# A change to a kernel

A Trainium2 kernel in raw Bass. Each change is traced through the code before it is run; then its result is given, and at the end why.

## The inputs

From the reference program:

~~~python
D_MODEL = 1024
BATCH = 1
SEQ = 512
DEPTH = 2
N_EVEN = (DEPTH + 1) // 2
N_ODD = DEPTH // 2
HGRN_HEADS = 4
HGRN_DK = 128
HGRN_DV = 128
HGRN_QK_WIDTH = HGRN_HEADS * HGRN_DK
HGRN_V_WIDTH = HGRN_HEADS * HGRN_DV
HGRN_CHUNK = 32
S5_WIDTH = D_MODEL // 2
S5_GROUP = 16
S5_GROUPS = S5_WIDTH // S5_GROUP
S5_STATE = 64
EVEN_PROJ = 2 * HGRN_QK_WIDTH + 2 * HGRN_V_WIDTH + S5_WIDTH
EVEN_MIX = HGRN_V_WIDTH + S5_WIDTH
GDN_HEADS = 8
GDN_DK = 128
GDN_DV = 128
GDN_QK = GDN_HEADS * GDN_DK
GDN_V = GDN_HEADS * GDN_DV
GDN_CONV = 4
GDN_CHUNK = 64
ODD_PROJ = 2 * GDN_QK + 2 * GDN_V + 2 * GDN_HEADS
PEER_HEADS = 8
PEER_NKEYS = 128
PEER_EXPERTS = PEER_NKEYS * PEER_NKEYS
PEER_DKEY = 256
PEER_DHALF = PEER_DKEY // 2
PEER_TOPK = 16
PEER_BLOCK = 128
RMS_EPS = 1e-6
L2_EPS = 1e-6
kernel_name = 'hybrid_hgrn2_s5_gdn_peer'
~~~

The reference program's inputs, by name, type and shape:

~~~text
x: float32 [1, 512, 1024]
norm_mix_w: float32 [2, 1024]
norm_ffn_w: float32 [2, 1024]
norm_out_w: float32 [1024]
ev_in_w: float32 [1, 1024, 2560]
ev_out_w: float32 [1, 1024, 1024]
hgrn_lb: float32 [2, 512]
hgrn_gn_w: float32 [1, 128]
s5_a_re: float32 [1, 32, 64]
s5_a_im: float32 [1, 32, 64]
s5_log_dt: float32 [1, 32]
s5_b_re: float32 [1, 32, 64, 16]
s5_b_im: float32 [1, 32, 64, 16]
s5_c_re: float32 [1, 32, 16, 64]
s5_c_im: float32 [1, 32, 16, 64]
s5_d: float32 [1, 32, 16]
s5_glu_w: float32 [1, 512, 512]
od_in_w: float32 [1, 1024, 4112]
od_out_w: float32 [1, 1024, 1024]
gdn_conv_w: float32 [1, 4, 3072]
gdn_a_log: float32 [1, 8]
gdn_dt_bias: float32 [1, 8]
gdn_gn_w: float32 [1, 128]
peer_wq: float32 [2, 1024, 2048]
peer_sub_keys: float32 [2, 2, 128, 128]
peer_u: float32 [2, 16384, 1024]
peer_v: float32 [2, 16384, 1024]
~~~

## The kernel

This version passes the check below. Parts that the changes do not touch are left out, as marked.

~~~python
import math
from contextlib import ExitStack
import concourse.bass as bass
from concourse import mybir
F32 = mybir.dt.float32
I32 = mybir.dt.int32
U32 = mybir.dt.uint32
ALU = mybir.AluOpType
ACT = mybir.ActivationFunctionType
AX = mybir.AxisListType
P = 128
D = 1024
T = 512
DC = D // P
TT = T // P
# ... lines 16 to 18 left out
ST = 16
GH = 8
PH = 8
NK = 128
# ... lines 23 to 32 left out
NS = 8
NS_LONG = 15
PAIRS = 4
HEADS = PH * TT
GT = 2 * P
ROUNDS = 2 * HEADS
ROUTE_SLOT = 9
# ... lines 40 to 52 left out
    def link(self, ins):
        self.k += 1
        ins.then_inc(self.sem, 1)
        self.eng.wait_ge(self.sem, self.base + self.k)
QUERY_AT = {1: (226, 242, 265, 270, 201, 210, 219, 235), 2: (482, 498, 521, 526, 477, 487, 492, 531)}
def query_at(gi, q):
# ... lines 59 to 65 stand in the diff
    return gi in QUERY_AT and q >= 4
def head_in_at(g, hd):
# ... lines 68 to 78 left out
def mixed_at(g):
    return state_at(g, ST) + 2
def first_at(m):
    return (264, 524)[m]
def spread(part):
    raw, at, by, rest, slots = SPREAD[part]
    def slot(t):
# ... lines 86 to 92 stand in the diff
    return back_at(m, p - 1) + 7 if p else first_at(m) + 11 + 6 * m
def z_at(m, c):
# ... lines 95 to 102 left out
    return 3 if p else 2.5
def out_at(gi):
# ... lines 105 to 111 stand in the diff
    _held = _uses.setdefault(slot_of(_i), [])
    SLOT_BEFORE[_i] = _held[-1] if _held else None
# ... lines 114 to 126 left out
def g_slot(g):
    return spread("even") if g else None
def weight_order():
    todo = []
# ... lines 131 to 142 left out
    for m in range(2):
        for p in range(4):
            for i in range(6):
                todo.append((spread(m)(front_at(m, p) + front_step(p) * i), 1, "m_mm", (4 * m + p) * 6 + i,
                             44 + 8 * (i // 2) + 2 * p + i % 2))
    todo.sort()
    return todo
WROUND = [int(x[0] // TOPK) for x in weight_order()]
# ... lines 151 to 157 stand in the diff
                todo += [(query_at(gi, q) + 1.5, "q", gi, q), (query_at(gi, q) + 4.5, "sc", gi, q)]
    for t in range(1, 2 * TT):
        todo += [(rows_at(t, i), "x", t, i) for i in range(8)]
    for t in range(2 * TT):
        todo += [(finish_at(t, i), "hy", t, i) for i in range(3)]
# ... lines 163 to 172 left out
class Paced:
    def __init__(self, start, steps, slot=None, first=0):
        self.start, self.steps, self.slot = start, steps, slot or (lambda t: t)
        self.due = self.slot(start + first)
    def upto(self, now):
        while self.due <= now:
            step = next(self.steps, None)
            self.due = math.inf if step is None else self.slot(self.start + step)
def trunk(nc, xT, wall, glu_w, s5_b, s5_bt, s5_c, small, uv_tab, out):
    ctx = ExitStack()
    with ctx:
# ... lines 184 to 192 left out
        mean_d = sb("mean_d", [P, P])
# ... lines 194 to 203 left out
        ps = [xps[i // 2][:, i % 2, :] for i in range(4)]
        ps += [ctx.enter_context(nc.psum_tensor(f"ps{i}", [P, T], F32)) for i in range(4, 8)]
        def region(at, *shape):
            n = 1
            for x in shape:
                n *= x
            assert at + n <= ARENA, (at, n)
            v = arena[:, at:at + n]
            if len(shape) == 2:
                return v.rearrange("p (a b) -> p a b", a=shape[0])
            if len(shape) == 3:
                return v.rearrange("p (a b c) -> p a b c", a=shape[0], b=shape[1])
            return v
# ... lines 217 to 219 left out
        norm_w = small_in("norm_w").rearrange("p (n k) -> p n k", k=DC)
# ... lines 221 to 224 left out
        eps_col = cols[:, 0:1]
        tab_c, tab_s = region(28160, ST, P), region(30208, ST, P)
        bw, baw = region(32256, 2, 4, P), region(33280, 2, 4, P)
        uT = region(34304, 4, GT)
        mixh = region(35328, HG, GT)
        turn_x, turn_y, turn_b = (region(36352 + GT * i, GT) for i in range(3))
        sg = region(36352, 4, GT)
# ... lines 232 to 235 left out
        bT, abT = region(18432, 2, 4, P), region(19456, 2, 4, P)
        tab_t = region(20480, 2, ST * 64)
        prod = [region(22528 + T * i, ST, 32) for i in range(4)]
        bmask = region(24576, P)
        place4 = region(42248, 4, 32)
# ... lines 241 to 247 stand in the diff
        turn_back = cols[:, 512:544].rearrange("p (s w) -> p s w", w=2)
        x_last = cols[:, 544:576].rearrange("p (s w) -> p s w", w=2)
# ... lines 250 to 286 left out
        sc = region(0, PH + 2, 2 * NK)
# ... lines 288 to 290 left out
        xn = region(7680, DC, GT)
# ... lines 292 to 302 left out
        hm = region(26112, DC, GT)
# ... lines 304 to 323 left out
        trt, nrt = rt[:, 0:GT], rt[:, GT:T]
# ... lines 325 to 331 left out
        def heads2(x):
            return x.rearrange("p (e t) -> p e t", e=2)
        def tiles4(x):
            return x.rearrange("p (j x) -> p j x", j=4)
        def tl(j):
            return slice(P * j, P * j + P)
        def own_tokens(gi):
            return slice(GT * (gi % 2), GT * (gi % 2) + GT)
# ... lines 340 to 378 left out
        arrived = [sem(f"arrived{i}") for i in range(NS_LONG)]
# ... lines 380 to 384 left out
        def _(sp):
            sp.dma_start(consts[:, :], small).then_inc(s["small_loaded"], 16)
            sp.dma_start(h[:, :, own_tokens(0)], xT[:, :, own_tokens(0)]).then_inc(x_loaded[0], 16)
# ... lines 388 to 397 left out
            sp.dma_start(h[:, :, own_tokens(1)], xT[:, :, own_tokens(1)]).then_inc(x_loaded[1], 16)
            sp.dma_start(glu_w2[0], glu_w).then_inc(s["glu_loaded"], 16)
# ... lines 400 to 414 left out
            for r in range(ROUNDS + 1):
# ... lines 416 to 426 left out
                if r == 7:
                    sp.wait_ge(s["e_mm"], 40)
                    sp.dma_start(glu_w2[1], glu_w).then_inc(s["glu_loaded"], 16)
# ... lines 430 to 441 left out
        def _(pool):
            own = Chain(pool, s["pool_own"])
# ... lines 444 to 459 left out
            def gather(g, k):
                at = g * TOPK + k
# ... lines 462 to 468 stand in the diff
                    pool.wait_ge(s["v_free"], SLOT_BEFORE[at] // 2 * 2 + 2)
                pool.indirect_dma_start(
# ... lines 471 to 473 left out
            for r in range(ROUNDS):
                if r == 14:
                    row = zT[:, 0, 0:P].bitcast(I32)
                    col = zT[:, 0, P:2 * P].bitcast(I32)
                    pool.wait_ge(s["xn_ready"], 2)
                    pool.iota(row, [[0, P]], base=0, channel_multiplier=1)
                    pool.iota(col, [[1, P]], base=0, channel_multiplier=0).then_inc(s["const_pool"], 1)
                for k in range(TOPK):
# ... lines 482 to 500 stand in the diff
                    pe.wait_ge(w_arrived[n % NSLOT], 16 * (n // NSLOT + 1))
                for k in range(4 * half, 4 * half + 4):
# ... lines 503 to 510 left out
            def query(gi, q, c):
                if c == 0:
                    side_free(("q", gi, q))
                    pe.wait_ge(s["xn_ready"], gi + 1)
                for half in range(2):
                    weights("q_mm", QUERY_N[gi, q] * 2 + c, half, side[:, GT * c:GT * c + GT],
                            [xn[:, k, :] for k in range(DC)])
            def scores(gi, q):
                side_free(("sc", gi, q))
                for j in range(4):
                    mm = pe.matmul(side[:, tl(j)], pq[:, j % 2, tl(j // 2)], keys[:, gi // 2, j % 2, :],
# ... lines 522 to 528 stand in the diff
                    if k % 4 == 3:
                        mm.then_inc(s["rows_mm"], 1)
# ... lines 531 to 535 left out
            def to_rows(t, i):
                side_free(("x", t, i))
                pe.wait_ge(s["xn_ready"], t // 2 + 1)
# ... lines 539 to 552 left out
                                   stop=True, skip_group_check=True)
                mm.then_inc(s["ids_mm"], 1)
# ... lines 555 to 560 stand in the diff
                    for j in range(2):
                        c = (block_of(2 * b + j) + 2 * half) % 4
                        mm = pe.matmul(ps[4 + half][32 * c:32 * c + 32, :], wdiag[:, b % PAIRS, j, :],
                                       pair_row(at + j, 1)[:, T * half:T * half + T],
                                       start=(g % PH == 0 and b % 4 == 0), stop=False, skip_group_check=True)
# ... lines 566 to 610 left out
            def u_rows(g):
                for i in range(4):
                    yield proj_at(g, ("u", i)) - proj_at(g, ("u", 0))
                    if i == 0:
                        pe.wait_ge(s["hm_ready"], 2 * g + 1)
                    if g == 0 and i:
                        pe.wait_ge(s["u_ready"], i)
                    if g and i == 0:
                        pe.wait_ge(s["rows_done"], 10)
                    if g and i >= 2:
                        pe.wait_ge(s["u_ready"], 4 + i - 1)
                    proj(g, ("u", i), 0, u_bank(g, i))
                    yield proj_at(g, ("u", i)) - proj_at(g, ("u", 0)) + 1.5
                    if i == 0:
                        pe.wait_ge(s["hm_ready"], 2 * g + 2)
                    proj(g, ("u", i), 1, u_bank(g, i))
            def pair_weights():
                pe.wait_ge(s["ab_ready"], 1)
                for i in range(2):
                    for q in range(4):
                        mm = pe.transpose(ps[(2, 7)[i]][:, tl(q)], abT[:, i, q, :], ident[:, :])
                    mm.then_inc(s["ab_tr"], 1)
                for q in range(4):
                    for i in range(2):
                        mm = pe.matmul(ps[3][:, tl(q)], bT[:, i, q, :],
                                       cw[:, i, 4 * q:4 * q + 4, :].rearrange("p a b -> p (a b)"),
                                       start=(q + i == 0), stop=(i == 1), skip_group_check=True)
                mm.then_inc(s["k0_mm"], 1)
                yield 0
# ... lines 640 to 698 left out
            def head_in(g, hd):
                n = 4 * g + hd
                b0, b1 = head_banks(g, hd)
                for j in range(4):
                    yield 3 * j
                    if j == 0 and g == 0 and hd >= 2:
                        pe.wait_ge(s["mixh_ready"], n - 1)
                    if j == 0 and g:
                        if hd:
                            pe.wait_ge(s["mixh_ready"], n)
                        else:
                            pe.wait_ge(s["u_ready"], 8)
# ... lines 711 to 756 left out
            def first_rows(t, part, chunks):
                banks = ((ps[6], ps[1]), (ps[2], ps[4]))[t]
                for c in chunks:
                    if part[0] == 0:
                        pe.wait_ge(s["first_w"], 16 * (4 if c < 4 else DC))
                    for k in part:
                        mm = pe.matmul(banks[c // 4][:, tl(c % 4)], first_w[c][:, k, :], mix[0][k][:, tl(t)],
                                       start=(c % 4 == 0 and k == 0), stop=(k == DC - 1), skip_group_check=True)
# ... lines 765 to 783 stand in the diff
            def first_scores(hd):
                side_free(("sc", 0, -1 - hd))
                for j in range(2):
# ... lines 787 to 792 stand in the diff
                for hd in range(2):
                    for c in range(2):
                        if hd + c:
                            yield 0.5 * (2 * hd + c)
                        n, at = WSLOT["q_mm", 2 * hd + c], GT * c + P * hd
                        for k in range(DC):
                            mm = pe.matmul(side[:, at:at + P], wring[:, n % NSLOT, k, :], xn[:, k, tl(1)],
                                           start=(k == 0), stop=(k == DC - 1), skip_group_check=True)
                        mm.then_inc(s["q_mm"], 1)
                yield 3
                side_free(("sc", 0, 0))
                for j in range(4):
                    mm = pe.matmul(side[:, tl(j)], pq[:, j % 2, tl(j // 2)], keys[:, 0, j % 2, :], start=(j == 0),
                                   stop=(j == 3), skip_group_check=True)
                mm.then_inc(s["side_mm"], 1)
            def rows_ahead():
                pe.wait_ge(s["u_ready"], 4)
                pe.wait_ge(s["mixh_ready"], 2)
                first_rows(0, (0, 1), range(4))
                yield 6
                pe.wait_ge(s["mixh_ready"], 3)
                first_rows(0, (2,), range(4))
                first_rows(0, (0, 1), range(4, DC))
# ... lines 816 to 845 stand in the diff
                for n in range(4):
                    o = ps[2 + n // 2][:, GT * (n % 2):GT * (n % 2) + GT]
                    for k in range(4):
                        mm = pe.matmul(o, glu_w2[1][:, k, P * n:P * n + P], uT[:, k, :], start=(k == 0), stop=(k == 3),
                                       skip_group_check=True)
                    if n % 2:
                        mm.then_inc(s["s5_glu"], 1)
                        if n == 1:
                            yield 1
            def gates_in(m):
                yield 10.5
                pe.wait_ge(s["tile_normed"], m + 1)
                if m:
                    pe.wait_ge(s["xn_ready"], 3)
# ... lines 860 to 1044 left out
            def out_rows(gi):
                z = out_step(gi)
                if gi >= 2:
# ... lines 1048 to 1054 stand in the diff
                    if c % 2 == 0 and c >= 4:
                        pe.wait_ge(s["out_added"], 4 * gi + c // 2 - 1)
# ... lines 1057 to 1059 left out
                for i in range(4):
                    yield 8 * z + 1 + i
                    pe.wait_ge(s["hsq_ready"], 4 * gi + i + 1)
                    for e in range(2):
                        mm = pe.matmul(ps[2][:, 0:GT], mean_d[:, :], hsq[gi - 1][i][:, GT * e:GT * e + GT],
# ... lines 1065 to 1075 stand in the diff
            paced += [Paced(back_at(m, p), back(m, p), spread(m)) for m in range(2) for p in range(4)]
            paced += [Paced(front_at(m, p), front(m, p), spread(m)) for m in range(2) for p in range(4)]
            paced += [Paced(out_at(gi), out_rows(gi), out_slot(gi)) for gi in range(1, 4)]
            for x in range(-360, 0):
# ... lines 1080 to 1103 stand in the diff
            for r in range(ROUNDS + 1):
                for x in range(2 * TOPK):
# ... lines 1106 to 1127 left out
        def _(act):
            own = Chain(act, s["act_own"])
            def squares(g):
                act.wait_ge(x_loaded[g], 16)
                for i in range(2):
                    act.activation((halves, halves1)[g][:, 4 * i:4 * i + 4, :], h[:, 4 * i:4 * i + 4, own_tokens(g)],
                                   ACT.Square).then_inc(s["sq_ready"], 1)
# ... lines 1135 to 1148 stand in the diff
            act.wait_ge(s["masks_built"], 1)
            squares(0)
            act.wait_ge(s["s5_theta"], 2)
            act.activation(cols[:, 32:48], cols[:, 32:48], ACT.Exp).then_inc(s["s5_trig_exp"], 1)
            act.activation(cols[:, 4:12], cols[:, 4:12], ACT.Exp).then_inc(s["s5_trig_exp"], 1)
# ... lines 1154 to 1158 left out
            def mark(ins):
                own.k += 1
                ins.then_inc(own.sem, 1)
            def settled():
                act.wait_ge(own.sem, own.base + own.k)
# ... lines 1164 to 1166 left out
            def scores(gi, q):
                act.wait_ge(s["side_mm"], SIDE_MM["sc", gi, q])
                if kept_apart(gi, q):
                    act.wait_ge(s["ids_ready"], 2 * PH * gi - PH + q + 1)
                elif q > 1:
                    act.wait_ge(s["ids_ready"], 2 * PH * gi + q - 1)
                elif gi:
                    act.wait_ge(s["ids_ready"], 2 * PH * (gi - 1) + PH + q + 1)
# ... lines 1175 to 1184 left out
            def to_rows(t, i):
                act.wait_ge(s["side_mm"], SIDE_MM["x", t, i])
                act.wait_ge(s["dot_done"], PH * TOPK * t - TOPK + 8 * (i // 4) + 7 + i // 2 % 2)
                act.activation(xrep[:, i // 2, T * (i % 2):T * (i % 2) + T], side[:, :],
                               ACT.Copy).then_inc(s["side_done"], 1)
            def soft(g):
                act.wait_ge(s["soft_in"], g + 1)
                act.activation(soft_e, sel_v, ACT.Exp, bias=soft_m, accum_out=soft_s).then_inc(s["soft_exp"], 1)
            def gelus(g, b):
# ... lines 1194 to 1203 left out
                for n in two:
                    m = act.activation(wdiag[:, b % PAIRS, n % 2, :], wdiag[:, b % PAIRS, n % 2, :], ACT.Copy,
                                       scale=gate[g % 2][:, n:n + 1])
                m.then_inc(s["w_ready"], 1)
            def y_rows(t):
                act.wait_ge(s["v_free"], (t + 1) * PH * TOPK)
# ... lines 1210 to 1216 left out
            def finish_last(i):
# ... lines 1218 to 1224 left out
                else:
                    act.wait_ge(s["tile_normed"], TT)
                    root = trt[:, tl(t % 2)]
                    own.link(act.activation(root, ps[1][:, 0:P], ACT.Ln, bias=eps_col))
                    act.activation(root, root, ACT.Exp, scale=-0.5).then_inc(s["tile_root"], 1)
            def finish(t, i):
# ... lines 1231 to 1238 left out
                else:
# ... lines 1240 to 1242 left out
                    root = trt[:, tl(t % 2)]
                    act.activation(root, side[:, 0:P], ACT.Ln, bias=eps_col).then_inc(s["side_done"], 1)
                    act.wait_ge(s["side_done"], SIDE["hy", t, i] + 1)
                    act.activation(root, root, ACT.Exp, scale=-0.5).then_inc(s["tile_root"], 1)
            def decay_rate():
                act.activation(na, small_in("ab")[:, 0:GH], ACT.Exp).then_inc(s["s5_trig_exp"], 1)
            def u_rows(g):
                for i in range(4):
                    yield proj_at(g, ("u", i)) - proj_at(g, ("u", 0)) + 3
                    act.wait_ge(s["e_mm"], PROJ_N[g, ("u", i)] + 1)
                    act.activation(uT[:, i, :], u_bank(g, i), ACT.Copy).then_inc(s["u_ready"], 1)
            def pair_weights():
                for i in range(2):
                    act.wait_ge(s["ab_tr"], i + 1)
                    act.activation(baw[:, i], ps[(2, 7)[i]][:, :].rearrange("p (q t) -> p q t", q=4),
                                   ACT.Copy).then_inc(s["baw_ready"], 1)
                yield 0
            def head_in(g, hd):
# ... lines 1261 to 1264 left out
                act.wait_ge(s["e_mm"], PROJ_N[g, (hd, 0)] + 1)
                act.activation(head_kd(g, hd), b0[:, lo], ACT.Sigmoid).then_inc(s["hg_f"], 1)
# ... lines 1267 to 1269 left out
                act.activation(head_key(g, hd), head_kd(g, hd), ACT.Identity, scale=noml[:, hd:hd + 1],
                               bias=oml[:, hd:hd + 1])
                act.activation(head_cum(g, hd), head_kd(g, hd), ACT.Ln, scale=oml[:, hd:hd + 1],
                               bias=lbv[:, hd:hd + 1]).then_inc(s["hg_ln"], 1)
                yield 6.5
                act.wait_ge(s["e_mm"], PROJ_N[g, (hd, 1)] + 1)
                act.activation(head_q(g, hd), b1[:, lo], ACT.Silu).then_inc(s["hg_q"], 1)
                yield 9.5
                act.wait_ge(s["e_mm"], PROJ_N[g, (hd, 2)] + 1)
                act.activation(head_v(g, hd), b0[:, lo], ACT.Copy).then_inc(s["hg_v"], 1)
                yield 12.5
                act.wait_ge(s["e_mm"], PROJ_N[g, (hd, 3)] + 1)
                act.activation(head_gate(g, hd), b1[:, lo], ACT.Silu).then_inc(s["hg_g"], 1)
            def head(g, hd):
# ... lines 1284 to 1290 left out
                act.activation(head_ke(g, hd), cum, ACT.Exp, scale=-1.0).then_inc(s["hg_exp"], 1)
                act.activation(kd, kd, ACT.Exp)
                act.activation(totH[:, hd, :], cum.rearrange("p (c l) -> p c l", l=HC)[:, :, HC - 1],
                               ACT.Exp).then_inc(s["hg_exp"], 1)
# ... lines 1295 to 1303 left out
                root = head_ke(g, hd)
                own.link(act.activation(root, b1[:, lo], ACT.Ln, bias=eps_col))
                act.activation(root, root, ACT.Exp, scale=-0.5).then_inc(s["hg_root"], 1)
            def first_glu():
                act.wait_ge(s["s5_ysum"], 3)
                act.activation(uT[:, 0:3, :], uT[:, 0:3, :], ACT.Gelu).then_inc(s["s5_gelu"], 1)
# ... lines 1310 to 1329 stand in the diff
                act.activation(pq[:, :, 0:P], side[:, :].rearrange("p (c t) -> p c t", c=2)[:, :, 0:P],
                               ACT.Copy).then_inc(s["side_done"], 1)
            def first_scores(hd):
                act.wait_ge(s["side_mm"], SIDE_MM["sc", 0, -1 - hd])
                act.activation(sc[:, hd, :], side[:, 0:GT], ACT.Copy).then_inc(s["side_done"], 1)
            def two_heads():
                act.wait_ge(s["q_mm"], 4)
                act.activation(pq, side[:, :].rearrange("p (c t) -> p c t", c=2), ACT.Copy).then_inc(s["side_done"], 1)
                yield 1.5
                act.wait_ge(s["side_mm"], SIDE_MM["sc", 0, 0])
                act.activation(sc[:, 2:4, :], side[:, :].rearrange("p (g k) -> p g k", g=2),
                               ACT.Copy).then_inc(s["side_done"], 1)
            def glu(g):
                act.wait_ge(s["s5_ysum"], 8)
                act.activation(uT, uT, ACT.Gelu).then_inc(s["s5_gelu"], 1)
                for i in range(2):
                    yield 2.5 + i
                    act.wait_ge(s["s5_glu"], 2 * g + i + 1)
                    act.activation(sg[:, 2 * i:2 * i + 2, :], heads2(ps[2 + i][:, :]),
                                   ACT.Sigmoid).then_inc(s["s5_sig"], 1)
            def gates_in(m):
                yield 14.5
                act.wait_ge(s["ba_mm"], m + 1)
                act.activation(beta_c, ps[2][:, 0:32].rearrange("p (t x) -> p t x", t=2)[:, :, 0:GH],
                               ACT.Sigmoid).then_inc(s["beta_ready"], 1)
# ... lines 1355 to 1357 left out
                act.activation(gt1, gt1, ACT.Ln, bias=ones[:, 0:1]).then_inc(s["a_ln"], 1)
# ... lines 1359 to 1363 left out
                act.activation(kbe_c, both[:, 0], ACT.Exp).then_inc(s["cols_exp"], 1)
                yield 20.5
                act.wait_ge(s["scale_cols"], m + 1)
                act.activation(tail_c, tail_c, ACT.Exp).then_inc(s["tail_exp"], 1)
            def front(m, p):
                n, step = 4 * m + p, front_step(p)
                for i in range(3):
# ... lines 1371 to 1383 left out
                    for e in range(2):
                        mm = act.activation(heads2(conv[i])[:, e, :], src[:, e, :], ACT.Copy,
                                            scale=conv_w[:, GH * i + 2 * p + e, 3:4])
# ... lines 1387 to 1398 left out
                    act.activation(raw[i][:, 0:T], raw[i][:, 0:T], ACT.Exp, scale=-0.5).then_inc(s["l2_root"], 1)
            def z_in(m):
                for i in range(4):
# ... lines 1402 to 1410 left out
                    act.activation(dst, heads2(ps[z_banks(m)[i]][:, :]), ACT.Silu).then_inc(s["z_done"], 1)
            def back(m, p):
# ... lines 1413 to 1419 left out
                act.activation(qdT, ps[1][:, :], ACT.Exp).then_inc(s["gq_exp"], 1)
# ... lines 1421 to 1423 left out
                for j in range(4):
                    mm = act.activation(lmT[:, tl(j)], ps[1][:, tl(j)], ACT.Relu, scale=-1.0,
                                        bias=dec_c[:, j % 2, hd[j]:hd[j] + 1])
                own.link(mm)
                act.activation(lmT, lmT, ACT.Exp, scale=-1.0).then_inc(s["lm_exp"], 1)
# ... lines 1429 to 1435 left out
                for j in range(4):
                    mm = act.activation(ktail[:, tl(j)], ps[1][:, tl(j)], ACT.Copy,
                                        scale=tail_c[:, j % 2, hd[j]:hd[j] + 1])
# ... lines 1439 to 1441 left out
                for j in range(4):
                    mm = act.activation(vb[:, tl(j)], ps[0][:, tl(j)], ACT.Copy,
                                        scale=beta_c[:, j % 2, hd[j]:hd[j] + 1])
# ... lines 1445 to 1464 left out
                act.activation(kbT, ps[3][:, :], ACT.Copy, scale=-1.0).then_inc(s["kc_ready"], 1)
                for t in range(2):
# ... lines 1467 to 1469 left out
                    act.activation(vnew, heads2(ps[2][:, 0:GT]), ACT.Copy).then_inc(s["vn_ready"], 1)
# ... lines 1471 to 1477 left out
                act.activation(xs, xs, ACT.Exp, scale=-0.5).then_inc(s["g_root"], 1)
            def out_rows(gi):
                z = out_step(gi)
                for i in range(4):
                    yield 2 * z * i + z + 3
                    act.wait_ge(s["out_added"], 4 * gi + i + 1)
                    act.activation(heads2(hsq[gi - 1][i]), h[:, 2 * i:2 * i + 2, own_tokens(gi)],
                                   ACT.Square).then_inc(s["hsq_ready"], 1)
                yield 8 * z + 5.5
                act.preload_act_table_set(ROOT_SET)
                act.wait_ge(s["hsum"], gi + 2)
# ... lines 1489 to 1498 stand in the diff
            paced += [Paced(front_at(m, p), front(m, p), spread(m)) for m in range(2) for p in range(4)]
            paced += [Paced(out_at(gi), out_rows(gi), out_slot(gi)) for gi in range(1, 4)]
# ... lines 1501 to 1507 stand in the diff
                first_tokens(i)
            soft(0)
            first_query(1)
# ... lines 1511 to 1517 stand in the diff
            for r in range(ROUNDS + 1):
                done = r // PH - 1 if r % PH == 0 and r else None
# ... lines 1520 to 1543 left out
        def _(dve):
            own = Chain(dve, s["dve_own"])
# ... lines 1546 to 1562 left out
            def norm_apply(n, root, src, dst, ks):
                for k in ks:
                    m = stt(dst[:, k, :], src[:, k, :], norm_w[:, n, k:k + 1], root, ALU.mult, ALU.mult)
                return m
# ... lines 1567 to 1604 left out
            def mixer_in(g):
                dve.wait_ge(s["root_ready"], g + 1)
# ... lines 1607 to 1613 stand in the diff
                    pc, psn = cols[:, 96 + 32 * m:112 + 32 * m], cols[:, 112 + 32 * m:128 + 32 * m]
# ... lines 1615 to 1695 left out
            def states(g):
                def total(q):
                    dve.wait_ge(s["s5_y"], ST * g + 4 * q + 4)
                    stt(by_pairs(q), by_pairs(q), small_in("s5_d")[:, q:q + 1], heads2(ps[3][:, 0:GT]), ALU.mult,
                        ALU.add).then_inc(s["s5_ysum"], 1)
                for st in range(ST):
# ... lines 1702 to 1716 left out
                    tt(zy, bu, sin, ALU.mult).then_inc(s["s5_xy"], 1)
                    yield at + 0.5
                    dve.wait_ge(s["s5_xy"], n + 1)
# ... lines 1720 to 1735 left out
                    if g and st >= 2:
                        dve.wait_ge(s["s5_y"], ST + st // 2 * 2)
# ... lines 1738 to 1752 left out
            def head(g, hd):
# ... lines 1754 to 1793 left out
                mark(stt(key, b0[:, 0:GT], gn_col[:, 0:1], ke, ALU.mult, ALU.mult))
                settled()
# ... lines 1796 to 1820 stand in the diff
            def settled():
                dve.wait_ge(own.sem, own.base + own.k)
            def route(g):
                keyed = score_rows(g // PH, g % PH).rearrange("p (c k) -> p c k", c=2)
                dve.wait_ge(s["side_done"], SIDE["sc", g // (2 * PH), {0: -1, 1: -2, PH: 0, PH + 1: 0}.get(g, g % PH)] + 1)
# ... lines 1826 to 1913 left out
            def tile_done(t):
                yield 10
                dve.wait_ge(s["tile_root"], t + 1)
                if t < TT:
                    m, n, root, src, dst = t // 2, 2, trt, h[:, :, own_tokens(t // 2)], hm
                    if m:
                        dve.wait_ge(s["z_mm"], 8)
                else:
                    n, root, src, dst = 4, trt[:, tl(t % 2)], h[:, :, tl(t % TT)], ysq
# ... lines 1923 to 2011 left out
            def back(m, p):
# ... lines 2013 to 2051 left out
                if m:
# ... lines 2053 to 2055 left out
                    tt(z, heads2(xs), z, ALU.mult).then_inc(s["mix1_ready"], 1)
# ... lines 2057 to 2059 left out
            def z_in(m):
                for i in range(4):
# ... lines 2062 to 2065 left out
                    tt(z, z, heads2(z_gate[i % 2]), ALU.mult).then_inc(s["mix1_ready"], 1)
            def out_rows(gi):
                z = out_step(gi)
                for i in range(4):
# ... lines 2070 to 2072 left out
                    tt(x, x, heads2(ps[i % 2][:, :]), ALU.add).then_inc(s["out_added"], 1)
                yield 8 * z + 6.5
                dve.wait_ge(s["h_root"], gi + 2)
                dve.wait_ge(s["out_added"], 4 * gi + 4)
# ... lines 2077 to 2081 left out
                mm.then_inc(s["xn_ready"], 1)
# ... lines 2083 to 2089 left out
            paced = [Paced(state_at(g, 0), states(g), g_slot(g)) for g in range(2)]
# ... lines 2091 to 2096 left out
            paced += [Paced(z_at(m, 0), z_in(m), spread(m)) for m in range(1)]
            paced += [Paced(back_at(m, p), back(m, p), spread(m)) for m in range(2) for p in range(4)]
            paced += [Paced(front_at(m, p), front(m, p), spread(m)) for m in range(2) for p in range(4)]
            paced += [Paced(out_at(gi), out_rows(gi), out_slot(gi)) for gi in range(1, 4)]
# ... lines 2101 to 2112 stand in the diff
            for r in range(ROUNDS + 1):
# ... lines 2114 to 2130 stand in the diff
                    for part in paced:
                        part.upto(TOPK * r + k + 0.5)
# ... lines 2133 to 2189 left out
~~~

## The check

Each version is built for the chip and then run in the instruction-level simulator with its race detector on. The run must end, and the outputs must be finite and agree with the reference within bounds. A version can fail by a data race, a semaphore race, a deadlock, NaN or inf, wrong values, a read of memory that it has not written, or a refusal by the build. The simulator fills memory that was never written with NaN and refuses most reads of bytes that still belong to an earlier tile. The race detector takes semaphore waits and drains, with what follows from them, as order. Queue order serves between TensorE's matmuls and transposes, except in the row-tile case below; on another engine it does not order a compute instruction's write after an earlier compute instruction's read, whatever the distance. It also counts as data races, when nothing orders them, two engines on one PSUM bank and 32-partition quadrant, reads included; two matmuls from different row tiles of one tiling mode into one bank and quadrant; and two Pool instructions in which different Q7 cores both read or both write the same 16 partitions, the cores being counted from each operand's start partition. A wait on an engine's compute instruction covers its earlier compute instructions. Most reads of SBUF or PSUM bytes last written under another tensor's name are refused, padding included.

## Change 1, to the kernel above

~~~diff
--- before.py
+++ after.py
@@ -59,7 +59,7 @@
     if gi in QUERY_AT:
         return QUERY_AT[gi][q]
     r = (-2, 14, 30, 46)[gi] + q
-    return 16 * r + (8 if r == 0 else 9 if r % 8 == 0 and r > 0 else 2)
+    return 16 * r + (12 if r == 0 else 9 if r % 8 == 0 and r > 0 else 2)
 QUERIES = sorted(((gi, q) for gi in range(4) for q in range(PH)), key=lambda x: query_at(*x))
 QUERY_N = {x: n for n, x in enumerate(QUERIES)}
 def kept_apart(gi, q):
@@ -86,7 +86,7 @@
         now = at + (t - raw) * by
         return now if now < rest else now + slots
     return slot
-SPREAD = {"even": (1, 8, 1.05, math.inf, 0), 0: (264, 264, 1.02, 380, 8), 1: (524, 524, 1.03, 637, 8)}
+SPREAD = {"even": (1, 11, 1.04, math.inf, 0), 0: (264, 264, 1.02, 380, 8), 1: (524, 524, 1.03, 637, 8)}
 def back_at(m, p):
     return first_at(m) + 32 + 6 * m + 34 * p
 def front_at(m, p):
@@ -105,7 +105,7 @@
     return (0, 126, z_at(0, DC) + 2, back_at(1, 3) + 34)[gi]
 LONG_FROM = 47 * TOPK
 def slot_of(at):
-    return at % NS if at < LONG_FROM else (at - LONG_FROM) % NS_LONG
+    return (at + 2) % NS if at < LONG_FROM else (at - LONG_FROM + 2) % NS_LONG
 SLOT_BEFORE, SLOT_USE = {}, {}
 _uses = {}
 for _i in range(ROUNDS * TOPK):
@@ -151,7 +151,7 @@
 WEIGHTS = [x[2:] for x in weight_order()]
 WSLOT = {(x[0], x[1]): n for n, x in enumerate(WEIGHTS)}
 def side_order():
-    todo = [(-10, "q", 0, -1), (-9, "sc", 0, -1), (-8, "q", 0, -2), (-7, "sc", 0, -2), (4.5, "q", 0, 0), (6.7, "sc", 0, 0)]
+    todo = [(-10, "q", 0, -1), (-9, "sc", 0, -1), (-8, "q", 0, -2), (-7, "sc", 0, -2), (8.5, "q", 0, 0), (10.7, "sc", 0, 0)]
     for gi in range(4):
         for q in range(PH):
             if gi or q > 1:
@@ -241,7 +241,7 @@
         glu_w2 = [region(13824, 4, T), region(26112, 4, T)]
         hstate = scr[:, 3, :].rearrange("p (a b) -> p a b", a=HG)
         halves = scr[:, :, :].rearrange("p a (b t) -> p (a b) t", b=2)
-        halves1 = region(0, DC, GT)
+        halves1 = region(26112, DC, GT)
         first_w = [region(9728 + 1024 * c if c < 4 else 17920 + 1024 * c, DC, P) for c in range(DC)]
         first_sq2 = [region(40200 + 1024 * t, DC, P) for t in range(2)]
         turn_pair = cols[:, 480:512].rearrange("p (s w) -> p s w", w=2)
@@ -462,7 +462,9 @@
                 if k == 0:
                     pool.wait_ge(s["ids_ready"], g + 1)
                     if g == 0:
-                        pool.wait_ge(s["first_mm"], 4)
+                        pool.wait_ge(s["first_mm"], 2)
+                if g == 0 and k in (4, 6):
+                    pool.wait_ge(s["first_mm"], 1 + k // 2)
                 if at == LONG_FROM:
                     pool.wait_ge(s["xn_ready"], 4)
                 if SLOT_BEFORE[at] is not None:
@@ -482,19 +484,16 @@
                     gather(r, k)
         @block.tensor
         def _(pe):
-            def norm_sum(g):
-                for k in range(DC):
+            def norm_sum(g, ks):
+                for k in ks:
                     if k % 4 == 0:
                         pe.wait_ge(s["sq_ready"], 2 * g + k // 4 + 1)
-                    mm = pe.matmul(ps[(2, 6)[g]][:, 0:GT], mean_d[:, :], (halves, halves1)[g][:, k, :], start=(k == 0),
+                    mm = pe.matmul(ps[(2, 0)[g]][:, 0:GT], mean_d[:, :], (halves, halves1)[g][:, k, :], start=(k == 0),
                                    stop=(k == DC - 1))
-                mm.then_inc(s["sum_ready"], 1)
+                if k == DC - 1:
+                    mm.then_inc(s["sum_ready"], 1)
             pe.wait_ge(s["const_pool"], 1)
-            norm_sum(0)
-            def second_norm():
-                pe.wait_ge(s["u_ready"], 4)
-                norm_sum(1)
-                yield 0
+            norm_sum(0, range(DC))
             def weights(stream, count, half, o, rhs, first=True):
                 n = WSLOT[stream, count]
                 if half == 0:
@@ -522,7 +521,8 @@
                                    start=(j == 0), stop=(j == 3), skip_group_check=True)
                 mm.then_inc(s["side_mm"], 1)
             def first_tokens():
-                pe.wait_ge(s["xn_first"], 1)
+                pe.wait_ge(s["xn_first"], 2)
+                pe.wait_ge(s["root_ready"], 2)
                 for k in range(DC):
                     mm = pe.matmul(ps[k // 4][:, tl(k % 4)], xn[:, k, tl(0)], ident[:, :], start=True, stop=True,
                                    skip_group_check=True)
@@ -555,6 +555,8 @@
             def values(g, b):
                 at = g * TOPK + 2 * b
                 pe.wait_ge(s["w_ready"], 8 * g + b + 1)
+                if g == 0 and b == 0:
+                    pe.wait_ge(s["out_added"], 4)
                 if b == 0 and g and g % PH == 0:
                     pe.wait_ge(s["y_copied"], g // PH)
                 for half in range(2):
@@ -765,19 +767,21 @@
                     if k == DC - 1 and c % 4 == 3:
                         mm.then_inc(s["first_mm"], 1)
             def first_sum(t):
-                for k in range(DC):
-                    if k % 4 == 0:
-                        pe.wait_ge(s["hsq_ready"], 2 * t + k // 4 + 1)
-                    mm = pe.matmul(ps[(3, 5)[t]][:, 0:P], mean_d[:, :], first_sq2[t][:, k, :], start=(k == 0),
-                                   stop=(k == DC - 1))
+                for n in range(DC):
+                    k = n if t == 0 else (n + 4) % DC
+                    if n % 4 == 0:
+                        pe.wait_ge(s["hsq_ready"], 2 * t + n // 4 + 1)
+                    mm = pe.matmul(ps[3][:, 0:P], mean_d[:, :], first_sq2[t][:, k, :], start=(n == 0),
+                                   stop=(n == DC - 1))
                 mm.then_inc(s["hsum"], 1)
             def first_query(hd):
                 side_free(("q", 0, -1 - hd))
-                pe.wait_ge(s["xn_first"], 1)
                 for c in range(2):
                     n = WSLOT["q_mm", 2 * hd + c]
                     pe.wait_ge(w_arrived[n % NSLOT], 16 * (n // NSLOT + 1))
                     for k in range(DC):
+                        if k % 4 == 0 and c == 0:
+                            pe.wait_ge(s["xn_first"], k // 4 + 1)
                         mm = pe.matmul(side[:, GT * c:GT * c + P], wring[:, n % NSLOT, k, :], xn[:, k, tl(0)],
                                        start=(k == 0), stop=(k == DC - 1), skip_group_check=True)
                 mm.then_inc(s["q_first"], 1)
@@ -787,6 +791,9 @@
                     mm = pe.matmul(side[:, tl(j)], pq[:, j, 0:P], keys[:, 0, j, :], start=(j == 0), stop=(j == 1),
                                    skip_group_check=True)
                 mm.then_inc(s["side_mm"], 1)
+            def tile_one_sum():
+                first_sum(1)
+                yield 0
             def two_heads():
                 side_free(("q", 0, 0))
                 pe.wait_ge(s["xn_ready"], 1)
@@ -816,30 +823,25 @@
                 yield 14
                 first_rows(0, (2,), range(4, DC))
             def first_glu():
-                def part(ks, n):
-                    o = ps[(0, 5)[n // 2]][:, GT * (n % 2):GT * (n % 2) + GT]
+                def part(ks, t):
                     for k in ks:
-                        mm = pe.matmul(o, glu_w2[0][:, k, P * n:P * n + P], uT[:, k, :], start=(n % 2 + k == 0),
-                                       stop=(k == 3), skip_group_check=True)
+                        for n in range(4):
+                            mm = pe.matmul(ps[(0, 5)[t]][:, tl(n)], glu_w2[0][:, k, P * n:P * n + P], uT[:, k, tl(t)],
+                                           start=(n + k == 0), stop=(k == 3), skip_group_check=True)
                     return mm
                 pe.wait_ge(s["s5_gelu"], 1)
                 pe.wait_ge(s["glu_loaded"], 16)
-                pe.wait_ge(s["root_ready"], 2)
-                for n in (0, 1):
-                    part(range(3), n)
+                part(range(3), 0)
                 yield 1.5
                 pe.wait_ge(s["hg_root"], 4)
-                for n in (2, 3):
-                    part(range(3), n)
+                part(range(3), 1)
                 yield 5
                 pe.wait_ge(s["mixh_ready"], 4)
                 first_rows(0, (3,), range(DC))
                 yield 11.5
                 pe.wait_ge(s["s5_gelu"], 2)
-                for n in range(4):
-                    mm = part((3,), n)
-                    if n % 2:
-                        mm.then_inc(s["s5_glu"], 1)
+                for t in range(2):
+                    part((3,), t).then_inc(s["s5_glu"], 1)
             def glu(g):
                 pe.wait_ge(s["s5_gelu"], 3)
                 pe.wait_ge(s["glu_loaded"], 32)
@@ -1048,7 +1050,7 @@
                     pe.wait_ge(s["mix1_ready"], 8 + 4 * (gi - 2))
                 else:
                     pe.wait_ge(s["mixh_ready"], 8)
-                    pe.wait_ge(s["mixu_ready"], 3)
+                    pe.wait_ge(s["mixu_ready"], 5)
                 for c in range(DC):
                     if c:
                         yield z * c
@@ -1065,11 +1067,11 @@
                                        start=(i + e == 0), stop=(i + e == 4), skip_group_check=True)
                 mm.then_inc(s["hsum"], 1)
             paced = [Paced(proj_at(g, ("u", 0)), u_rows(g), g_slot(g)) for g in range(2)]
-            paced += [Paced(-147.5, pair_weights()), Paced(-104, second_norm())]
+            paced += [Paced(-147.5, pair_weights())]
             paced += [Paced(state_at(g, 0) - 2.5, states(g), g_slot(g)) for g in range(2)]
             paced += [Paced(head_in_at(g, hd), head_in(g, hd), g_slot(g)) for g in range(2) for hd in range(HG)]
             paced += [Paced(head_at(g, hd), head(g, hd), g_slot(g)) for g in range(2) for hd in range(HG)]
-            paced += [Paced(-80, first_glu()), Paced(mixed_at(1) + 1, glu(1), g_slot(1)), Paced(3.25, two_heads())]
+            paced += [Paced(-80, first_glu()), Paced(mixed_at(1) + 1, glu(1), g_slot(1)), Paced(4.5, tile_one_sum()), Paced(7.25, two_heads())]
             paced += [Paced(-95, rows_ahead())]
             paced += [Paced(first_at(m), gates_in(m), spread(m)) for m in range(2)]
             paced += [Paced(z_at(m, 0), z_in(m), spread(m)) for m in range(2)]
@@ -1080,24 +1082,29 @@
                 for part in paced:
                     part.upto(x / 2)
             low, high = range(4), range(4, DC)
-            pe.wait_ge(s["s5_xy"], ST)
-            first_rows(1, low, range(3))
             pe.wait_ge(s["mixu_ready"], 2)
             first_rows(0, high, range(DC))
-            first_rows(1, low, range(3, 6))
+            pe.wait_ge(s["s5_sig"], 2)
+            norm_sum(1, low)
             first_sum(0)
-            first_rows(1, low, range(6, DC))
-            first_rows(1, high, range(2))
+            norm_sum(1, high)
             first_query(0)
             first_scores(0)
             first_tokens()
-            first_rows(1, high, range(2, DC))
+            pe.wait_ge(s["s5_xy"], ST)
+            first_rows(1, low, high)
             first_query(1)
             across(0)
             first_scores(1)
+            pe.wait_ge(s["mixu_ready"], 4)
             for i in range(8):
                 first_tile_rows(i)
-            first_sum(1)
+                if i < 4:
+                    first_rows(1, high, (4 + i,))
+                elif i < 6:
+                    first_rows(1, low, range(2 * i - 8, 2 * i - 6))
+                else:
+                    first_rows(1, high, range(2 * i - 12, 2 * i - 10))
             queries = {query_at(gi, q): (gi, q) for gi in range(4) for q in range(PH) if gi or q > 1}
             rows = {rows_at(t, i): (t, i) for t in range(1, 2 * TT) for i in range(8)}
             finishes = {finish_at(t, i): (t, i) for t in range(2 * TT) for i in range(3)}
@@ -1135,14 +1142,12 @@
             def norm_root(g):
                 act.preload_act_table_set(ROOT_SET)
                 act.wait_ge(s["sum_ready"], g + 1)
-                root = (trt, nrt)[g]
-                own.link(act.activation(root, ps[(2, 6)[g]][:, 0:GT], ACT.Ln, bias=eps_col))
-                act.activation(root, root, ACT.Exp, scale=-0.5).then_inc(s["root_ready"], 1)
-            def second_norm():
-                act.wait_ge(s["mixh_ready"], 1)
+                own.link(act.activation(trt, ps[(2, 0)[g]][:, 0:GT], ACT.Ln, bias=eps_col))
+                act.activation(trt, trt, ACT.Exp, scale=-0.5).then_inc(s["root_ready"], 1)
+            def second_squares():
+                act.wait_ge(s["e_mm"], 20)
                 squares(1)
-                yield 12
-                norm_root(1)
+                yield 0
             act.wait_ge(s["small_loaded"], 16)
             act.activation(cols[:, 16:32], small_in("s5_ldt"), ACT.Exp).then_inc(s["s5_trig_exp"], 1)
             act.wait_ge(s["const_pool"], 1)
@@ -1310,20 +1315,22 @@
                 yield 12.5
                 act.wait_ge(s["s5_ysum"], 4)
                 act.activation(uT[:, 3, :], uT[:, 3, :], ACT.Gelu).then_inc(s["s5_gelu"], 1)
-                for i in range(2):
-                    yield 14 + i
-                    act.wait_ge(s["s5_glu"], i + 1)
-                    act.activation(sg[:, 2 * i:2 * i + 2, :], heads2(ps[(0, 5)[i]][:, :]),
-                                   ACT.Sigmoid).then_inc(s["s5_sig"], 1)
+                for t in range(2):
+                    for i in range(2):
+                        yield 14 + 2 * t + i
+                        act.wait_ge(s["s5_glu"], t + 1)
+                        act.activation(sg[:, 2 * i:2 * i + 2, tl(t)], tiles4(ps[(0, 5)[t]][:, :])[:, 2 * i:2 * i + 2, :],
+                                       ACT.Sigmoid).then_inc(s["s5_sig"], 1)
             def first_norm(t):
-                for i in range(2):
-                    act.wait_ge(s["out_added"], 2 * t + i + 1)
+                for n in range(2):
+                    i = (n, 1 - n)[t]
+                    act.wait_ge(s["out_added"], 2 * t + n + 1)
                     act.activation(first_sq2[t][:, 4 * i:4 * i + 4, :], h[:, 4 * i:4 * i + 4, tl(t)],
                                    ACT.Square).then_inc(s["hsq_ready"], 1)
+                yield 1.5
                 act.preload_act_table_set(ROOT_SET)
                 act.wait_ge(s["hsum"], t + 1)
-                act.wait_ge(s["hm_ready"], 4)
-                own.link(act.activation(nrt[:, tl(t)], ps[(3, 5)[t]][:, 0:P], ACT.Ln, bias=eps_col))
+                own.link(act.activation(nrt[:, tl(t)], ps[3][:, 0:P], ACT.Ln, bias=eps_col))
                 act.activation(nrt[:, tl(t)], nrt[:, tl(t)], ACT.Exp, scale=-0.5).then_inc(s["h_root"], 1)
             def first_query(hd):
                 act.wait_ge(s["q_first"], hd + 1)
@@ -1489,10 +1496,10 @@
                 own.link(act.activation(nrt, ps[2][:, 0:GT], ACT.Ln, bias=eps_col))
                 act.activation(nrt, nrt, ACT.Exp, scale=-0.5).then_inc(s["h_root"], 1)
             paced = [Paced(proj_at(g, ("u", 0)), u_rows(g), g_slot(g)) for g in range(2)]
-            paced += [Paced(-147, pair_weights()), Paced(-112, second_norm())]
+            paced += [Paced(-147, pair_weights()), Paced(-83, second_squares())]
             paced += [Paced(head_in_at(g, hd), head_in(g, hd), g_slot(g)) for g in range(2) for hd in range(HG)]
             paced += [Paced(head_at(g, hd), head(g, hd), g_slot(g), 0 if g or hd else -18) for g in range(2) for hd in range(HG)]
-            paced += [Paced(-81.5, first_glu()), Paced(mixed_at(1), glu(1), g_slot(1)), Paced(5.25, two_heads())]
+            paced += [Paced(-81.5, first_glu()), Paced(mixed_at(1), glu(1), g_slot(1)), Paced(4, first_norm(1)), Paced(9.25, two_heads())]
             paced += [Paced(first_at(m), gates_in(m), spread(m)) for m in range(2)]
             paced += [Paced(z_at(m, 0), z_in(m), spread(m)) for m in range(2)]
             paced += [Paced(back_at(m, p), back(m, p), spread(m)) for m in range(2) for p in range(4)]
@@ -1501,7 +1508,9 @@
             for x in range(-360, 0):
                 for part in paced:
                     part.upto(x / 2)
-            first_norm(0)
+            for _ in first_norm(0):
+                pass
+            norm_root(1)
             first_query(0)
             first_scores(0)
             for i in range(2):
@@ -1511,7 +1520,6 @@
             first_scores(1)
             for i in range(8):
                 first_tile_rows(i)
-            first_norm(1)
             queries = {query_at(gi, q): (gi, q) for gi in range(4) for q in range(PH) if gi or q > 1}
             rows = {rows_at(t, i): (t, i) for t in range(1, 2 * TT) for i in range(8)}
             finishes = {finish_at(t, i): (t, i) for t in range(2 * TT) for i in range(3)}
@@ -1607,7 +1615,7 @@
                 if g:
                     dve.wait_ge(s["e_mm"], 20)
                 for i in range(2):
-                    norm_apply(0, (trt, nrt)[g], h[:, :, own_tokens(g)], hm,
+                    norm_apply(0, trt, h[:, :, own_tokens(g)], hm,
                                range(4 * i, 4 * i + 4)).then_inc(s["hm_ready"], 1)
             for m in range(8):
                 if m:
@@ -1796,25 +1804,41 @@
                 tt(mixh[:, hd, :], key, head_gate(g, hd), ALU.mult).then_inc(s["mixh_ready"], 1)
             def glu(g):
                 yield 4
+                if g:
+                    dve.wait_ge(s["s5_sig"], 6)
+                    for i in range(2):
+                        x = uT[:, 2 * i:2 * i + 2, :]
+                        mm = tt(x, x, sg[:, 2 * i:2 * i + 2, :], ALU.mult)
+                    mm.then_inc(s["mixu_ready"], 1)
+                else:
+                    first_gate(0)
+            def first_gate(t):
                 for i in range(2):
-                    dve.wait_ge(s["s5_sig"], 2 * g + (2 if g else i + 1))
-                    x = uT[:, 2 * i:2 * i + 2, :]
-                    mm = tt(x, x, sg[:, 2 * i:2 * i + 2, :], ALU.mult)
-                    if i or g == 0:
-                        mm.then_inc(s["mixu_ready"], 1)
-                if g == 0:
-                    mixer_in(1)
+                    dve.wait_ge(s["s5_sig"], 2 * t + i + 1)
+                    x = uT[:, 2 * i:2 * i + 2, tl(t)]
+                    tt(x, x, sg[:, 2 * i:2 * i + 2, tl(t)], ALU.mult).then_inc(s["mixu_ready"], 1)
             def first_added(t):
                 banks = ((ps[6], ps[1]), (ps[2], ps[4]))[t]
-                for i in range(2):
-                    dve.wait_ge(s["first_mm"], 2 * t + i + 1)
+                for n in range(2):
+                    i = (n, 1 - n)[t]
+                    dve.wait_ge(s["first_mm"], 2 * t + n + 1)
                     x = h[:, 4 * i:4 * i + 4, tl(t)]
                     tt(x, x, tiles4(banks[i][:, :]), ALU.add).then_inc(s["out_added"], 1)
+            def first_weighted(i):
+                dve.wait_ge(s["out_added"], i + 1)
+                mark(tt(xn[:, 4 * i:4 * i + 4, tl(0)], h[:, 4 * i:4 * i + 4, tl(0)],
+                        norm_w[:, 1, 4 * i:4 * i + 4].unsqueeze(2).to_broadcast([P, 4, P]), ALU.mult))
+            def first_scaled():
+                settled()
+                dve.wait_ge(s["h_root"], 1)
+                for i in range(2):
+                    x = xn[:, 4 * i:4 * i + 4, tl(0)]
+                    tt(x, x, nrt[:, tl(0)].unsqueeze(1).to_broadcast([P, 4, P]), ALU.mult).then_inc(s["xn_first"], 1)
             def first_apply(t):
                 dve.wait_ge(s["h_root"], t + 1)
                 dve.wait_ge(s["out_added"], 2 * t + 2)
                 norm_apply(1, nrt[:, tl(t)], h[:, :, tl(t)], xn[:, :, tl(t)],
-                           range(DC)).then_inc(s[("xn_first", "xn_ready")[t]], 1)
+                           range(DC)).then_inc(s["xn_ready"], 1)
             def mark(ins):
                 own.k += 1
                 ins.then_inc(own.sem, 1)
@@ -2101,12 +2125,15 @@
             for x in range(-360, 0):
                 for part in paced:
                     part.upto(x / 2)
+            first_gate(1)
             first_added(0)
-            first_apply(0)
+            for i in range(2):
+                first_weighted(i)
+            first_scaled()
+            mixer_in(1)
             for _ in route(0):
                 pass
             across(0)
-            first_added(1)
             nxt = route(1)
             for _ in range(6):
                 next(nxt)
@@ -2114,17 +2141,23 @@
                 for k in range(TOPK):
                     if r < ROUNDS:
                         dot(r, k)
-                    if r == 0 and k == 1:
+                    if r == 0 and k == 3:
+                        first_added(1)
+                    if r == 0 and k == 5:
                         first_apply(1)
                     for part in paced:
                         part.upto(TOPK * r + k)
                     if k == 5:
                         for _ in nxt:
                             pass
-                    if k == (14 if r % PH == 0 else ROUTE_SLOT):
+                    if r and k == (14 if r % PH == 0 else ROUTE_SLOT):
                         nxt = route(r + 2) if r + 2 < ROUNDS else iter(())
+                    if r == 1 and k == 2:
+                        nxt = route(2)
                     next(nxt, None)
-                    if k % 2 == 0:
+                    if k % 2 == 0 or r == 1 and k < 5:
+                        next(nxt, None)
+                    if r == 1 and k < 5:
                         next(nxt, None)
                     if r + 1 < ROUNDS and k == 7:
                         across(r + 1)
~~~

### Trace

1. Hunks in order.
- `query_at`: round-0 offset 8→12. `SPREAD["even"]`: start 8→11, rate 1.05→1.04. `slot_of`: shifted by 2. `side_order`: ("q",0,0) and ("sc",0,0) move to 8.5 and 10.7.
- `halves1`: arena 0→26112.
- Pool: first gather needs `first_mm` 2, then 3 at k=4 and 4 at k=6.
- PE: `norm_sum` split, bank ps[6]→ps[0]; `first_tokens` waits; `values` gains `out_added` 4; `first_sum` order and bank ps[3]; `first_query` waits by halves; `first_glu` split by token tile; `mixu_ready` 3→5; pre-loop order.
- ACT: `squares(1)` moves to -83, `norm_root(1)` after `first_norm(0)` and into trt; sigmoids by tile; `first_norm` becomes a generator.
- DVE: `first_gate`, `first_weighted`, `first_scaled`; `mixer_in(1)`, `first_added(1)`, `first_apply(1)` and `route(2)` move.

2. Are gather slots written while first weights are still read? `first_w` spans 9728..13824 (c=0..3) and 22016..26112 (c=4..7); `glu_w2[0]` is 13824..15872. The printed sizes fit eight 2048-word slots over 9728..26112, though the ring's own line is left out. On that layout k=0..3 use slots 2..5 (13824..22016), k=4,5 use slots 6,7 (c=4..7), and k=6,7 use slots 0,1 (c=0..3). `glu_w2[0]` is read by PE before `first_mm` 2. Increment 3 comes from c=7, k=7 of tile 1 and increment 4 from c=3. The waits 1+4//2=3 and 1+6//2=4 match.

3. Does the shift break slot reuse? `SLOT_BEFORE` is rebuilt from `slot_of`. At 751 the slot is 1; at 752 it is 2, last used at 744, so Pool waits `v_free` 746. `values` reads with `pair_row(at + j, 1)`, row by row. The printed users agree; `pair_row` itself is left out.

4. `halves1` now equals `hm`. ACT's squares wait `e_mm` 20, after all 4+16 projections of group 0 that read `hm`. `mixer_in(1)` rewrites it after `root_ready` 2, which follows `sum_ready` 2, the last PE read. `glu_w2[1]` at the same address waits `e_mm` 40. No overlap in time. The -83 slot precedes `first_glu` at -81.5, whose later work needs `mixh_ready` 4, so group 0's projections should precede it; `head_in_at` is left out.

5. trt is reused. `norm_root(1)` overwrites it after `sum_ready` 2; that follows `sq_ready`, ACT's `e_mm` 20 and PE's `hm_ready` 2, hence `mixer_in(0)`'s reads are done. nrt is now used only by tile norms, so removal of the `hm_ready` 4 wait loses no reader.

6. ps[0] ordering. `first_glu` writes ps[0] after `s5_gelu` 1, an ACT instruction later than the old `root_ready` 2 position. `norm_sum(1)` waits `s5_sig` 2, both tile-0 sigmoids. `first_tokens` waits `root_ready` 2, after the Ln read. For ps[1] in `first_tokens`, `xn_first` 2 follows DVE's `first_added(0)`. ps[5] keeps `hg_root` 4, and its sigmoid reads reach PE through `mixu_ready` 4.

7. Accumulation bits in the new `part`: k outer, n inner; only n=k=0 starts. By the Trainium skill's PSUM page that clears the bank, so n=1..3 at k=0 overwrite and later k add. The last call of each tile increments `s5_glu`: 1, 2. Group 1 still waits 3, 4. `norm_sum(1)` is split around `first_sum(0)`, but the banks are 0 and 3, so neither start clears the other.

8. Counts. `s5_sig`: four, then two, so 6 fits `glu(1)`. `mixu_ready`: two, two, one, so 5 fits `out_rows(1)`. PE reads uT tile 0 after 2 and tile 1 after 4. `hsum`, `hsq_ready`, `h_root` keep 2, 4 and 2 before `out_rows`.

9. Tile 1 rows. PE does c=4..7 low, then i=0..3 gives c=4..7 high (`first_mm` 3), i=4,5 gives c=0..3 low, i=6,7 gives c=0,1 then 2,3 high (`first_mm` 4). `first_added(1)` takes i=1 (ps[4]) at 3 and i=0 (ps[2]) at 4. ACT squares half 1 at `out_added` 3 and half 0 at 4; `first_sum(1)` reads k=4..7 at `hsq_ready` 3, then 0..3 at 4. They agree. Each bank starts at c%4==0, k=0.

10. ps[4] is next written by `values(0,0)`; the added `out_added` 4 orders it after DVE. ps[2] and ps[3] go next to group 1, from slot 11. PE has waited `xn_ready` 1 at 7.25 in `two_heads`, which follows `out_added` 4 and `h_root` 2, so DVE's and ACT's reads are closed. `first_sum(1)` into ps[3] waits `hsq_ready` 3, later on ACT than `first_norm(0)`'s Ln. Before that, `first_sum(0)` follows `s5_gelu` 2 and so `s5_ysum` 4. The bank of `across` is left out.

11. New DVE operands: `first_weighted` multiplies [P,4,P] by norm_w broadcast [P,4,P]; `first_scaled` multiplies in place by nrt broadcast. All lie in SBUF and are FP32. RAW on h: `out_added` i+1. RAW on xn: `mark` then `settled()`. nrt: `h_root` 1. PE's waits 1 and 2 match the two increments; c=1 follows c=0's waits.

12. sg overlaps `turn_x` and its neighbours. DVE's `first_gate(1)` read must precede the `states(1)` writes, and queue order does not serve. PE waits `mixu_ready` 4 before any group 1 projection, and `states(1)` consumes PE results made after it. Closed. uT's rewrite by ACT waits a later `e_mm`, also after that point.

13. Cycle in round 0? DVE dots 0..3 need `first_mm` 2 and xrep; then `first_added(1)` needs `first_mm` 4, all pre-loop on PE. ACT at 4 waits `out_added`, PE at 4.5 sums, ACT at 5.5 gives `h_root` 2, DVE at k=5 applies after dot 5, then PE at 7.25 goes on. The chain ends. One question remains: ACT's `soft(1)` must not sit before 5.5 if DVE's `route(1)` raises `soft_in` only after its first 14 steps. That line is left out.

14. `route(2)` now starts at r=1, k=2, takes three steps at each of k=2,3,4 and is drained at k=5; `across(2)` is at k=7, and `route(3)` starts at k=9. Its scores come from query(0,2) at 12, finished near 16.5, before 18. Side order: 8.5, 10.7, 13.5 against PE 7.25, 10.25, 12: same order. Weight order is derived from the same functions, though the ring lines are left out.

15. Weighing: no printed line gives a fault. The riskiest new access is the early gather into slots 6,7 and 0,1 over `first_w`, closed by `pool.wait_ge(s["first_mm"], 1 + k // 2)`. What remains is a possible hang in unseen ACT placement or weight-ring lines. The forecast is a pass.

Verdict before the run: it passes the check (chance of passing: 75 in 100).

### Result

The version passed the check. It also gave the right result on a Trainium2 chip.

## Why change 1 passed

A near version failed with a data race:

~~~text
PsumBankConflict: PSUM bank conflict (core 0): Activation READ(ps5) and the earlier PE WRITE(ps5) both use PSUM bank 5, partitions 64-95, and nothing orders them: the earlier instruction is PE instruction #659 and engine Activation is only synchronized with PE instructions through #656.
Prior Instruction I-5437 :  PE Matmult out=[dt.float32@ps5_set+32768:[[512, 32], [1, 512]]] in=[dt.float32@arena_set+19456:[[42888, 128], [1, 512]], dt.float32@scr_set+64:[[2048, 128], [1, 32]]] start_tensor_calc=False stop_tensor_calc=False tile_size=(128, 32) tile_position=(0, 64)  update:S[v_free]++1
[cut]
~~~

From that version to this one:

~~~diff
--- before.py
+++ after.py
@@ -772,5 +772,5 @@
                     if n % 4 == 0:
                         pe.wait_ge(s["hsq_ready"], 2 * t + n // 4 + 1)
-                    mm = pe.matmul(ps[(3, 5)[t]][:, 0:P], mean_d[:, :], first_sq2[t][:, k, :], start=(n == 0),
+                    mm = pe.matmul(ps[3][:, 0:P], mean_d[:, :], first_sq2[t][:, k, :], start=(n == 0),
                                    stop=(n == DC - 1))
                 mm.then_inc(s["hsum"], 1)
@@ -1331,5 +1331,5 @@
                 act.preload_act_table_set(ROOT_SET)
                 act.wait_ge(s["hsum"], t + 1)
-                own.link(act.activation(nrt[:, tl(t)], ps[(3, 5)[t]][:, 0:P], ACT.Ln, bias=eps_col))
+                own.link(act.activation(nrt[:, tl(t)], ps[3][:, 0:P], ACT.Ln, bias=eps_col))
                 act.activation(nrt[:, tl(t)], nrt[:, tl(t)], ACT.Exp, scale=-0.5).then_inc(s["h_root"], 1)
             def first_query(hd):
~~~

The easiest place to break was the bank of the second tile sum, now run inside round 0. `values` writes `ps[4 + half]`, so ps[5] is a live accumulator there. The near version summed tile 1 into ps[5] by `ps[(3, 5)[t]]`. The message shows a PE matmul with `update:S[v_free]++1` on ps5, partitions 64-95, unordered with an Activation read; the read is the Ln of `first_norm(1)`, since only its bank and the matching matmul differ from the version that passed. #656 is likely the sum's last matmul, reached through `hsum`; #659 comes after it.

The added `out_added` 4 in `values` cannot help, because that read comes after it. Before the change the sum and Ln stood ahead of the round loops. `values(0, 0)` waits `w_ready` 1, raised by a later ACT instruction, and such a wait covers ACT's earlier ones.

`ps[3][:, 0:P]` removes the sharing. `first_sum(1)` overwrites the bank only after `hsq_ready` 3, an ACT square issued after tile 0's Ln. Tile 1's Ln is closed for PE by `xn_ready` 1 in `two_heads`, which follows `h_root` 2; group 1 starts near slot 11. The rule, two engines on one bank and quadrant unordered, is in the check and on the Trainium skill's PSUM page.

The trace in hindsight. The forecast was right. Step 10 decided it: `hsq_ready` 3 orders the rewrite of ps[3], and `xn_ready` 1 closes its read. It did not say that ps[5] was unusable because `values` holds it, and step 15 ranked the gather higher. Step 5 is false at "nrt is now used only by tile norms": `out_rows` also writes nrt from `ps[2][:, 0:GT]`; no hazard follows. Steps 2, 4, 10, 13 and 14 leaned on left-out lines: ring layout, `head_in_at`, the bank of `across`, placement of `soft(1)`, weight ring. The pass settles steps 13 and 14's doubts for the simulator; the chip run separately gave the right result.

To carry over. When a PSUM sum and its read move from before a loop into it, list every matmul that the loop issues into that bank and check that the reader is ordered before the next one.
